# A change to a kernel

A Trainium2 kernel in Tile. Each change is traced through the code before it is run; then its result is given, and at the end why.

## The inputs

From the reference program:

~~~python
D_MODEL = 1024
BATCH = 1
SEQ = 1024
DEPTH = 2
DEC_BATCH = 8
DEC_SEQ = 1
PAST_LEN = 1024
PAGE_SIZE = 128
N_META = 16
HEAD_DIM = 64
ATT_WIDTH = D_MODEL // 2
ATT_HEADS = ATT_WIDTH // HEAD_DIM
ATT_KV_HEADS = ATT_HEADS // 4
KV_WIDTH = ATT_KV_HEADS * HEAD_DIM
WINDOW = 128
ATT_BLOCK = 128
ROPE_THETA = 10000.0
S5_WIDTH = D_MODEL // 4
S5_GROUP_CH = 16
S5_GROUPS = S5_WIDTH // S5_GROUP_CH
S5_STATE = 64
SSD_WIDTH = D_MODEL // 4
SSD_HEAD_DIM = 64
SSD_HEADS = SSD_WIDTH // SSD_HEAD_DIM
SSD_GROUPS = 2
SSD_STATE = 64
SSD_CONV = 4
SSD_CHUNK = 128
SSD_CONV_DIM = SSD_WIDTH + 2 * SSD_GROUPS * SSD_STATE
MIX_WIDTH = ATT_WIDTH + S5_WIDTH + SSD_WIDTH
N_IN = ATT_WIDTH + 2 * KV_WIDTH + S5_WIDTH + SSD_WIDTH + SSD_CONV_DIM + SSD_HEADS
FFN_HIDDEN = ((8 * D_MODEL + 3 * 256 - 1) // (3 * 256)) * 256
NORM_EPS = 1e-6
kernel_name = "hymba_swa_s5_ssd_decoder_step"
F32 = jnp.float32
_first_inputs = setup_inputs
_narrow_inputs = setup_inputs
~~~

The reference program's inputs, by name, type and shape:

~~~text
x_prompt: float32 [1, 1024, 1024]
x_sample: float32 [8, 1, 1024]
cache_k: float32 [2, 8, 128, 2, 64]
cache_v: float32 [2, 8, 128, 2, 64]
state_s5_re: float32 [2, 8, 16, 64]
state_s5_im: float32 [2, 8, 16, 64]
state_ssd_conv: float32 [2, 8, 3, 512]
state_ssd: float32 [2, 8, 4, 64, 64]
meta_tokens: float32 [16, 1024]
ln1_g: float32 [2, 1024]
w_in: float32 [2, 1024, 1796]
attn_sinks: float32 [2, 8]
attn_out_g: float32 [2, 512]
s5_a_re: float32 [2, 16, 64]
s5_a_im: float32 [2, 16, 64]
s5_log_dt: float32 [2, 16]
s5_b_re: float32 [2, 16, 64, 16]
s5_b_im: float32 [2, 16, 64, 16]
s5_c_re: float32 [2, 16, 16, 64]
s5_c_im: float32 [2, 16, 16, 64]
s5_d: float32 [2, 256]
s5_glu_w: float32 [2, 256, 256]
s5_glu_b: float32 [2, 256]
s5_out_g: float32 [2, 256]
ssd_conv_w: float32 [2, 4, 512]
ssd_conv_b: float32 [2, 512]
ssd_dt_bias: float32 [2, 4]
ssd_a_log: float32 [2, 4]
ssd_d: float32 [2, 4]
ssd_norm_g: float32 [2, 256]
w_out: float32 [2, 1024, 1024]
ln2_g: float32 [2, 1024]
w_gate: float32 [2, 1024, 2816]
w_up: float32 [2, 1024, 2816]
w_down: float32 [2, 2816, 1024]
lnf_g: float32 [1024]
~~~

## The kernel

This version passes the check below. Parts that the changes do not touch are left out, as marked.

~~~python
import math
from contextlib import ExitStack
import concourse.bass as bass
import concourse.tile as tile
from concourse import mybir
F32 = mybir.dt.float32
F32R = mybir.dt.float32r
BF16 = mybir.dt.bfloat16
AF = mybir.ActivationFunctionType
ALU = mybir.AluOpType
AX = mybir.AxisListType
PSUM = bass.MemoryType.PSUM
DRAM = bass.MemoryType.DRAM
D = 1024
NMETA = 16
SEQ = 1024
NDEC = 8
NTOK = NMETA + SEQ + NDEC
DEPTH = 2
FH = 2816
NHID = FH // 128
TH = (528, 520)
T0 = (0, 528)
NPR = (528, 512)
CH = (((0, 264), (264, 528)), ((0, 264), (264, 520)))
CHN = (((16, 272), (272, 528)), CH[1])
NK8 = (66, 64)
HGROUPS = ((0, 8), (8, 16), (16, 22))
EPS = 1e-6
MT = ["xs0", "xs1", "B", "C", "dt", "u0", "u1", "k", "v", "q0", "q1", "q2", "q3", "z0", "z1"]
def build(ctx, tc, A):
    nc = tc.nc
    V, S, G, PE = nc.vector, nc.scalar, nc.gpsimd, nc.tensor
    cst = ctx.enter_context(tc.tile_pool(name="cst", bufs=1))
    hlp = ctx.enter_context(tc.tile_pool(name="hlp", bufs=8))
    hhp = ctx.enter_context(tc.tile_pool(name="hhp", bufs=8))
    wp = ctx.enter_context(tc.tile_pool(name="wp", bufs=3))
    stp = ctx.enter_context(tc.tile_pool(name="stp", bufs=3))
    ftp = ctx.enter_context(tc.tile_pool(name="ftp", bufs=2))
    slp = ctx.enter_context(tc.tile_pool(name="slp", bufs=29))
    smp = ctx.enter_context(tc.tile_pool(name="smp", bufs=16))
    kvp = ctx.enter_context(tc.tile_pool(name="kvp", bufs=1))
    big = ctx.enter_context(tc.tile_pool(name="big", bufs=2, space=PSUM))
    mxp = ctx.enter_context(tc.tile_pool(name="mxp", bufs=6, space=PSUM))
    drp = ctx.enter_context(tc.tile_pool(name="drp", bufs=1, space=DRAM))
    uid = [0]
    def nm(s):
        uid[0] += 1
        return f"{s}_{uid[0]}"
    lend = {"from": "s", "half": None, "psum": "o"}
    PSB = {"o": 3, "a": 3}
    def slot():
        if lend["from"] == "hl":
            t = lend["half"]
            if t is not None:
                lend["half"] = None
                return t
            t = hlp.tile([128, 2, 528], F32R, tag="hl", name=nm("hs"))
            lend["half"] = t[:, 1].bitcast(F32)
            return t[:, 0].bitcast(F32)
        return slp.tile([128, 528], F32, tag="s", name=nm("s"))
    def together(*jobs):
        alive = list(jobs)
        while alive:
            for job in list(alive):
                g, lend["from"], lend["psum"] = job
                if next(g, job) is job:
                    alive.remove(job)
        lend.update({"from": "s", "half": None, "psum": "o"})
    def steps(g, n):
        for _ in range(n):
            next(g, None)
    def one_by_one(*jobs):
        for g in jobs:
            together((g, "s", "o"))
    def small():
        return smp.tile([128, 64], F32, tag="m" + lend["psum"], name=nm("m"), bufs=8)
    def pbig():
        return big.tile([128, 512], F32, tag="b", name=nm("pb"))
    def pmx():
        return mxp.tile([128, 512], F32, tag="x" + lend["psum"], name=nm("px"), bufs=PSB[lend["psum"]])
    def dram(shape, s):
        return drp.tile(shape, F32, tag=nm("d" + s), name=nm("d" + s))
    def const(shape, s, dt=F32):
        return cst.tile(shape, dt, tag=nm("c" + s), name=nm("c" + s))
    def load(out, in_):
        nc.sync.dma_start(out=out, in_=in_)
    evn = [0]
    def evac(out, in_):
        evn[0] += 1
        if evn[0] % 2:
            S.copy(out, in_)
        else:
            V.tensor_copy(out, in_)
    ident = const([128, 128], "id")
    tri = const([128, 128], "tri")
    kvsel = const([64, 128], "kvs")
    pk = const([128, A["pack"].shape[1]], "pack")
    identb = const([128, 128], "idb", BF16)
    maskb = const([128, 256], "mkb", BF16)
    ones = const([128, 128], "ones")
    V.memset(ones, 1.0)
    epst = const([128, 1], "eps")
    V.memset(epst, EPS)
    kz = const([128, 2, 656], "kz")
    hz = const([128, 2, 4, 2, 67], "hz")
    sz = const([128, 2, 8, 2, 8], "sz")
    for t in (kz, hz, sz):
        G.memset(t, 0.0)
    po = PACK_OFF
    def load_consts():
        load(ident, A["ident"])
        load(tri, A["tri"])
        load(kvsel, A["kvsel"])
        mf = slot()
        load(mf[:, 0:256], A["mask"])
        V.tensor_copy(identb, ident)
        V.tensor_copy(maskb, mf[:, 0:256])
    def par(name, l=None):
        o, n = po[name]
        if l is None:
            return pk[:, o:o + n]
        n //= DEPTH
        return pk[:, o + l * n:o + (l + 1) * n]
    x = [None, None]
    def load_x(hf):
        x[hf] = [slp.tile([128, 528], F32, tag="s", name=nm("x")) for k in range(8)]
        for c0, c1 in CH[hf]:
            for k in range(8):
                load(x[hf][k][:, c0:c1], A["xt"][k, :, T0[hf] + c0:T0[hf] + c1])
    def weights(src, nk):
        raw = wp.tile([128, 8, 128], F32, tag="wr", name=nm("wr"), bufs=2)
        with tc.high_priority(offset=3000):
            load(raw[:, 0:nk], src)
        wh = wp.tile([128, 8, 128], F32R, tag="wh", name=nm("wh"))
        S.copy(wh[:, 0:nk], raw[:, 0:nk])
        wl = wp.tile([128, 8, 128], F32R, tag="wl", name=nm("wl"))
        V.tensor_sub(wl[:, 0:nk], raw[:, 0:nk], wh[:, 0:nk].bitcast(F32))
        return wh, wl
    def split(dst, cols, src, view=None):
        h, l = dst[:, 0, cols], dst[:, 1, cols]
        if view is not None:
            h, l = view(h), view(l)
        S.copy(h, src)
        V.tensor_sub(l, src, h.bitcast(F32))
    def mm3(ps, w, acts, c0, c1):
        wh, wl = w
        n = len(acts)
        for k in range(n):
            ah, al = acts[k][:, 0, c0:c1], acts[k][:, 1, c0:c1]
            PE.matmul(ps, wh[:, k, :], ah, start=(k == 0), stop=False)
            PE.matmul(ps, wh[:, k, :], al, start=False, stop=False)
            PE.matmul(ps, wl[:, k, :], ah, start=False, stop=(k == n - 1))
    def rstd_of(tiles, c0, c1, nfeat, scale2, out=None):
        n = c1 - c0
        acc = None
        for t in tiles:
            sq = ftp.tile([128, 264], F32, tag="sq", name=nm("sq"), bufs=3)
            S.activation(sq[:, :n], t[:, c0:c1], AF.Square)
            if acc is None:
                acc = sq
            else:
                G.tensor_tensor(acc[:, :n], acc[:, :n], sq[:, :n], ALU.add)
        ps = pmx()
        PE.matmul(ps[:, :n], ones, acc[:, :n], start=True, stop=True)
        rs = ftp.tile([128, 264], F32, tag="rs", name=nm("rs")) if out is None else out
        S.activation(rs[:, :n], ps[:, :n], AF.Sqrt, bias=epst[:, 0:1], scale=scale2 / nfeat)
        V.reciprocal(rs[:, :n], rs[:, :n])
        return rs
    def norm_split(tiles, chunks, nfeat, gains, outs):
        for c0, c1 in chunks:
            n = c1 - c0
            rs = rstd_of(tiles, c0, c1, nfeat, 1.0)
            for i, t in enumerate(tiles):
                xn = ftp.tile([128, 264], F32, tag="xn", name=nm("xn"))
                V.scalar_tensor_tensor(xn[:, :n], t[:, c0:c1], gains[:, i:i + 1], rs[:, :n], ALU.mult, ALU.mult)
                split(outs[i], slice(c0, c1), xn[:, :n])
    def norm_inplace(tiles, chunks, nfeat, gains, scale2=1.0):
        for c0, c1 in chunks:
            n = c1 - c0
            rs = rstd_of(tiles, c0, c1, nfeat, scale2)
            for i, t in enumerate(tiles):
                V.scalar_tensor_tensor(t[:, c0:c1], t[:, c0:c1], gains[:, i:i + 1], rs[:, :n], ALU.mult, ALU.mult)
    def hl():
        return hlp.tile([128, 2, 528], F32R, tag="hl", name=nm("hl"))
    def hh():
        return hhp.tile([128, 2, 528], F32R, tag="hh", name=nm("hh"))
    def chunks_of(l, hf):
        return CH[hf] if l + 1 < DEPTH else CHN[hf]
    P = {}
    for l in range(DEPTH):
        for hf in range(2):
            T = TH[hf]
# ... lines 194 to 197 left out
            P[l, hf, "ud"] = dram([2, 128, NDEC], "ud")
            P[l, hf, "q"] = dram([4, 128, T], "q")
            P[l, hf, "mixa"] = dram([4, 128, T], "mixa")
            for j in range(4):
                P[l, hf, f"mix{j}"] = P[l, hf, "mixa"][j]
            for j in range(4, 8):
                P[l, hf, f"mix{j}"] = dram([128, T], "mix")
    def in_norm(l, hf, new):
        xn = [new() for _ in range(8)]
        g = par("ln1", l)
        rs = slot()
        for c0, c1 in CH[hf]:
            for k, t in enumerate(x[hf]):
                h, lo = xn[k][:, 0, c0:c1], xn[k][:, 1, c0:c1]
                S.activation(h, t[:, c0:c1], AF.Copy, scale=g[:, k:k + 1])
                V.scalar_tensor_tensor(lo, t[:, c0:c1], g[:, k:k + 1], h.bitcast(F32), ALU.mult, ALU.subtract)
            rstd_of(x[hf], c0, c1, D, 1.0, rs[:, c0:c1])
        return xn, rs
    def in_proj(l, hf, xr):
        xn, rs = xr
        T = TH[hf]
        nk = NK8[hf]
        for mi, name in enumerate(MT):
            w = weights(A["w_in"][l, mi], 8)
            st = stp.tile([128, 528], F32, tag="st", name=nm("st"))
            for c0, c1 in CH[hf]:
                n = c1 - c0
                ps = pbig()
                mm3(ps[:, :n], w, xn, c0, c1)
                if name == "dt":
                    V.tensor_mul(st[0:4, c0:c1], ps[0:4, :n], rs[0:4, c0:c1])
                elif name[0] == "u":
                    e = min(c1, NPR[hf])
                    sv = st[:, 0:8 * nk].rearrange("p (s k) -> p k s", s=8)
                    by8 = lambda t: t.rearrange("p (k s) -> p k s", s=8)
                    V.tensor_mul(sv[:, c0 // 8:e // 8, :], by8(ps[:, :e - c0]), by8(rs[:, c0:e]))
                    if e < c1:
                        V.tensor_mul(st[:, e:c1], ps[:, e - c0:n], rs[:, e:c1])
                else:
                    V.tensor_mul(st[:, c0:c1], ps[:, :n], rs[:, c0:c1])
            with tc.high_priority(offset=3000):
                if name == "dt":
                    load(P[l, hf, "dt"], st[0:4, :T])
                elif name[0] == "u":
                    load(P[l, hf, "u"][int(name[1])], st[:, :8 * nk])
                    if T > 8 * nk:
                        load(P[l, hf, "ud"][int(name[1])], st[:, 8 * nk:T])
                elif name[0] == "q":
                    load(P[l, hf, "q"][int(name[1])], st[:, :T])
                else:
                    load(P[l, hf, name], st[:, :T])
            yield
    S5 = {}
    def s5_prep(l):
# ... lines 252 to 254 left out
        def t8():
            cnt[0] += 1
            return sc[:, cnt[0] - 1, :]
        def mul(a, b, o=None):
            o = t8() if o is None else o
            V.tensor_mul(o, a, b)
            return o
        def add(a, b, o=None):
            o = t8() if o is None else o
            V.tensor_add(o, a, b)
            return o
        def sub(a, b, o=None):
            o = t8() if o is None else o
            V.tensor_sub(o, a, b)
            return o
        def ts(a, s1, s2, o0, o1, o=None):
            o = t8() if o is None else o
            V.tensor_scalar(o, a, s1, s2, o0, o1)
            return o
        def stt(a, s, b, o0, o1, o=None):
            o = t8() if o is None else o
            V.scalar_tensor_tensor(o, a, s, b, o0, o1)
            return o
        are, aim = par("are", l), par("aim", l)
        dt = t8()
        S.activation(dt, par("ldt", l), AF.Exp)
        mag = mul(dt, are)
        S.activation(mag, mag, AF.Exp)
# ... lines 283 to 287 left out
        c1 = 6.28125
# ... lines 289 to 296 left out
        def horner(cs):
            q = t8()
            V.tensor_scalar_mul(q, z, cs[-1])
            for c in cs[-2::-1]:
                V.scalar_tensor_tensor(q, q, c, z, ALU.add, ALU.mult)
            return q
# ... lines 303 to 311 left out
        pw = cst.tile([128, 2, 9, 8], F32, tag=f"pw{l}", name=f"pw{l}")
# ... lines 313 to 319 left out
        def cmul(ar, ai, br, bi, orr, oi):
            mul(ar, br, t1)
            mul(ai, bi, t2)
            sub(t1, t2, orr)
            mul(ar, bi, t1)
            mul(ai, br, t2)
            add(t1, t2, oi)
# ... lines 327 to 331 left out
        add(den, t1, den)
        V.reciprocal(den, den)
        xr = t8()
        V.tensor_scalar_add(xr, pr[1], -1.0)
# ... lines 336 to 352 left out
        def b16(t):
            return t.unsqueeze(2).to_broadcast([128, 8, 16])
# ... lines 355 to 391 left out
        r8 = cst.tile([128, 8], F32, tag=f"r8{l}", name=f"r8{l}")
# ... lines 393 to 424 left out
            def pb(e, t, n):
                return t[:, e, 0:n, p:p + 2].rearrange("p d a -> p a d").unsqueeze(2).to_broadcast([128, 2, 16, n])
            def cb_(t, n):
                return t[:, p:p + 2, :].unsqueeze(3).to_broadcast([128, 2, 16, n])
# ... lines 429 to 477 left out
    def s5(l, hf):
        tabs, tabr, dV, dW, dT, pw, r8 = S5[l]
        nk = NK8[hf]
        T = TH[hf]
# ... lines 482 to 487 left out
        if dec:
            s0 = kvp.tile([128, 2, 8, 8], F32, tag="s5st", name=nm("s5st"))
# ... lines 490 to 492 left out
            hn = kvp.tile([128, 2, 8, 8], F32, tag="s5hn", name=nm("s5hn"))
        car = kvp.tile([128, 2, 8], F32, tag=f"s5car{hf}", name=nm("s5car"))
        ys = []
        for r in range(2):
# ... lines 497 to 501 left out
            ut = kvp.tile([128, 8, 80], F32, tag="ut", name=nm("ut"))
# ... lines 503 to 514 left out
            def vmat(p, e, h):
                o = ((p % 2) * 2 + e) * 128 + 64 * h
                return vm[p // 2][:, o:o + 64]
# ... lines 518 to 525 left out
            C_, S_ = tcv[:, 0, :, 0:nk], tcv[:, 1, :, 0:nk]
# ... lines 527 to 596 left out
            if dec:
                yt2 = smp.tile([16, 8, 8], F32, tag="yd", name=nm("yd"), bufs=1)
# ... lines 599 to 625 left out
        Y = []
# ... lines 627 to 638 left out
        Z = [slot(), slot()]
# ... lines 640 to 651 left out
        norm_inplace(Z, chunks, 256, gg, scale2=1.0 / 16)
# ... lines 653 to 659 left out
    def ssd(l, hf):
        T, NP = TH[hf], NPR[hf]
# ... lines 662 to 666 left out
        if dec:
            cst8 = kvp.tile([128, 4, 8, 3], F32, tag="cst8", name=nm("cst8"))
# ... lines 669 to 709 left out
        sm5 = kvp.tile([128, 9, 20], F32, tag="ssds", name=nm("ssds"), bufs=2)
# ... lines 711 to 725 left out
        S.activation(e_, e_, AF.Exp, scale=-1.0)
# ... lines 727 to 764 left out
        for c0, nq, bi in blocks:
# ... lines 766 to 789 left out
            E = slot()
# ... lines 791 to 808 left out
            for t in range(2):
                py = pmx()
                for r in range(2):
                    o_ = py[64 * r:64 * r + 64, 0:nq]
                    PE.matmul(o_, xd_[0:nq, (2 * t + r) * 64:(2 * t + r) * 64 + 64],
                              E[0:nq, (2 * t + r) * nq:(2 * t + r + 1) * nq], start=True, stop=(hT is None))
                    if hT is not None:
                        PE.matmul(o_, hT[:, r, :], cz4[:, t, r, :], start=False, stop=True)
                V.scalar_tensor_tensor(yt[t][:, cols], X[t][:, cols], par("ssdd", l)[:, t:t + 1], py[:, 0:nq],
                                       ALU.mult, ALU.add)
            pst = pmx()
            for g in range(2):
                PE.matmul(pst[64 * g:64 * g + 64, 0:128], btok[:, 64 * g:64 * g + 64],
                          xd_[0:nq, 256 + 128 * g:256 + 128 * g + 128], start=True, stop=True)
            hN = kvp.tile([128, 2, 64], F32, tag="hT", name=nm("hT"), bufs=3)
            if hT is None:
                V.tensor_copy(hN.rearrange("p r d -> p (r d)"), pst[:, 0:128])
            else:
# ... lines 827 to 836 left out
        for t in range(2):
            zi, th = slot(), slot()
            load(zi[:, :T], P[l, hf, f"z{t}"])
            S.activation(th[:, :T], zi[:, :T], AF.Tanh, scale=0.5)
            V.scalar_tensor_tensor(zi[:, :T], th[:, :T], 1.0, zi[:, :T], ALU.add, ALU.mult)
            V.scalar_tensor_tensor(yt[t][:, :T], zi[:, :T], 0.5, yt[t][:, :T], ALU.mult, ALU.mult)
        norm_inplace(yt, CH[hf], 256, par("ssdg", l))
        for t in range(2):
            load(P[l, hf, f"mix{6 + t}"], yt[t][:, :T])
    def ssd_dec(l, X, Bt, Ct, dt, dA, yt):
        NP = NPR[1]
        pb = pmx()
        PE.transpose(pb[0:8, 0:128], Bt[:, NP:NP + 8], ident)
        PE.transpose(pb[0:8, 128:256], Ct[:, NP:NP + 8], ident)
        bc = smp.tile([8, 256], F32, tag="bc", name=nm("bc"), bufs=1)
        V.tensor_copy(bc, pb[0:8, 0:256])
        db = dram([8, 256], "bc")
        load(db, bc)
        dd = small()
        q = dd[0:8, 0:64].rearrange("p (a h t b) -> p a h t b", a=2, h=2, t=2)
        for a, src in ((0, dt), (1, dA)):
            for h in range(2):
                V.tensor_mul(q[:, a, h], src[0:8, 16:20].rearrange("p (t h) -> p h t", h=2)[:, h].unsqueeze(2)
                             .to_broadcast([8, 2, 8]), ident[0:8, 0:8].unsqueeze(1).to_broadcast([8, 2, 8]))
        pq = pmx()
        for h in range(2):
            for a in range(2):
                PE.matmul(pq[64 * h:64 * h + 64, 16 * a:16 * a + 16], ones[0:8, 0:64],
                          dd[0:8, (a * 2 + h) * 16:(a * 2 + h) * 16 + 16], start=True, stop=True)
        dx = small()
        S.activation(dx[:, 16:32], pq[:, 16:32], AF.Exp)
        for t in range(2):
            V.tensor_mul(dx[:, 8 * t:8 * t + 8], pq[:, 8 * t:8 * t + 8], X[t][:, NP:NP + 8])
        for t in range(2):
# ... lines 871 to 874 left out
            load(hs[:, 0:512], A["ssdst"][l, t])
            load(b3, db[:, 64 * t:64 * t + 64].unsqueeze(0).to_broadcast([128, 8, 64]))
            load(c3, db[:, 128 + 64 * t:128 + 64 * t + 64].unsqueeze(0).to_broadcast([128, 8, 64]))
            V.tensor_mul(h3, h3, dx[:, 16 + 8 * t:24 + 8 * t].unsqueeze(2).to_broadcast([128, 8, 64]))
            V.tensor_mul(b3, b3, dx[:, 8 * t:8 * t + 8].unsqueeze(2).to_broadcast([128, 8, 64]))
            V.tensor_add(h3, h3, b3)
            load(A["o_ssds"][l, t], hs[:, 0:512])
            V.tensor_mul(c3, c3, h3)
            ysum = small()
            V.tensor_reduce(ysum[:, 0:8], c3, axis=AX.X, op=ALU.add)
            V.scalar_tensor_tensor(yt[t][:, NP:NP + 8], X[t][:, NP:NP + 8], par("ssdd", l)[:, t:t + 1], ysum[:, 0:8],
                                   ALU.mult, ALU.add)
    kvprev = {}
    def rows32(dst, src, cols):
        for a in range(2):
            for s in range(2):
                d0, s0 = a * 64 + s * 32, a * 64 + (1 - s) * 32
                yield d0, s0
    def attn(l, hf):
        T, NP = TH[hf], NPR[hf]
# ... lines 895 to 918 left out
        for i in range(4):
            PE.transpose(pvt[:, 128 * i:128 * i + 128], vt[:, f0 + 128 * i:f0 + 128 * i + 128], ident)
        evac(vtok[:, 0:512], pvt)
        if hf == 0:
            vmeta = kvp.tile([16, 128], F32, tag="vmeta", name=nm("vmeta"))
            pvm = pmx()
            PE.transpose(pvm[0:16, 0:128], vt[:, 0:16], ident)
            V.tensor_copy(vmeta, pvm[0:16, 0:128])
            kp = kvp.tile([128, 256], F32, tag="kvprev", name=nm("kvprev"))
            for lo, hi, h in halves:
                G.tensor_copy(kp[lo:hi, 0:128], kz[lo:hi, h, 400:528])
            G.tensor_copy(kp[:, 128:256], vtok[:, 384:512])
            kvprev[l] = kp
        else:
            kn = small()
            for lo, hi, h in halves:
                load(A["o_kp"][l, lo:hi], kz[lo:hi, h, 128 + 384:128 + 512])
                G.tensor_copy(kn[lo:hi, 0:8], kz[lo:hi, h, 640:648])
            load(A["o_vp"][l], vt[:, 384:512])
            load(A["o_kn"][l], kn[:, 0:8])
            load(A["o_vn"][l], vt[:, 512:520])
        nsk = small()
        V.tensor_scalar_mul(nsk[:, 0:8], par("sink", l), -1.0)
        ss = kvp.tile([128, 528], F32, tag="rsa", name=nm("rsa"), bufs=2)
        def finish(o_, c0, n):
            ov = o_[:, 0:4 * n].rearrange("p (j t) -> p j t", j=4)
            load(P[l, hf, "mixa"][:, :, c0:c0 + n].rearrange("j p t -> p j t"), ov)
            sq = slot()
            S.activation(sq[:, 0:4 * n], o_[:, 0:4 * n], AF.Square)
            G.tensor_tensor(sq[:, 0:2 * n], sq[:, 0:2 * n], sq[:, 2 * n:4 * n], ALU.add)
            G.tensor_tensor(sq[:, 0:n], sq[:, 0:n], sq[:, n:2 * n], ALU.add)
            pss = pmx()
            PE.matmul(pss[:, 0:n], ones, sq[:, 0:n], start=True, stop=True)
            S.copy(ss[:, c0:c0 + n], pss[:, 0:n])
        def rope(c0, nq):
            qa, qb = slot(), slot()
            qav = qa[:, 0:4 * nq].rearrange("p (j t) -> p j t", j=4)
            qbv = qb[:, 0:4 * nq].rearrange("p (j t) -> p j t", j=4)
            load(qav, pq[:, :, c0:c0 + nq].rearrange("j p t -> p j t"))
            for d0, s0 in rows32(qb, pq, None):
                load(qbv[d0:d0 + 32], pq[:, s0:s0 + 32, c0:c0 + nq].rearrange("j p t -> p j t"))
            cb = cos[:, c0:c0 + nq].unsqueeze(1).to_broadcast([128, 4, nq])
            sb = sin[:, c0:c0 + nq].unsqueeze(1).to_broadcast([128, 4, nq])
            G.tensor_tensor(qav, qav, cb, ALU.mult)
            G.tensor_tensor(qbv, qbv, sb, ALU.mult)
            V.tensor_add(qav, qav, qbv)
            return qav
        def geometry(c0, nq, bi):
            if hf == 0 and c0 == 0:
                return 0, 0, 16, 128
            if hf == 0 and bi == 0:
                return 16, 0, 144, 112
            return 128, c0 - 128 + off, 256, 0
        nskv = nsk[:, 0:8].rearrange("p (v j) -> p j v", v=2)
        def scores(blk, qav, jp):
            c0, nq, bi = blk
            nb, k0, nkk, m0 = geometry(*blk)
            sm = small()
            mxx, nmx, den, es, rc = [sm[0:nq, 4 * i:4 * i + 4] for i in range(5)]
            v22 = lambda t: t.rearrange("p (j v) -> p j v", j=2)
            sk = nskv[0:nq, 2 * jp:2 * jp + 2, :]
            pss, ps_ = [], []
            for j2 in range(2):
                ps = pmx()
                psv = ps[0:nq, 0:2 * nkk].rearrange("p (h k) -> p h k", h=2)
                PE.matmul(psv, identb[0:nq, 0:nq], maskb[0:nq, m0:m0 + nkk].unsqueeze(1).to_broadcast([nq, 2, nkk]),
                          start=True, stop=False)
                PE.matmul(psv, qav[:, 2 * jp + j2, :], kz[:, :, k0:k0 + nkk], start=False, stop=True)
                V.tensor_reduce(mxx[:, 2 * j2:2 * j2 + 2], psv, axis=AX.X, op=ALU.max)
                pss.append(psv)
            V.scalar_tensor_tensor(v22(nmx), v22(mxx), -0.125, sk, ALU.mult, ALU.min)
            V.tensor_sub(v22(es), v22(nmx), sk)
            for j2 in range(2):
                p_ = slot()
                pv = p_[0:nq, 0:2 * nkk].rearrange("p (h k) -> p h k", h=2)
                for h in range(2):
                    j = 2 * j2 + h
                    S.activation(pv[:, h, :], pss[j2][:, h, :], AF.Exp, bias=nmx[:, j:j + 1], scale=0.125,
                                 accum_out=den[:, j:j + 1])
                ps_.append(pv)
            S.activation(es, es, AF.Exp)
            V.tensor_add(den, den, es)
            V.reciprocal(rc, den)
            for j in range(4):
                V.tensor_scalar_mul(ps_[j // 2][:, j % 2, :], ps_[j // 2][:, j % 2, :], rc[:, j:j + 1])
            return ps_
        def values(blk, ps_, jp, po_):
            c0, nq, bi = blk
            nb, k0, nkk, m0 = geometry(*blk)
            ptp = pmx() if nb else None
            ptc = pmx()
            for j2 in range(2):
                for kv in range(2):
                    o = (2 * kv + j2) * nq
                    pv = ps_[j2][:, kv, :]
                    if nb:
                        PE.transpose(ptp[0:nb, o:o + nq], pv[:, 0:nb], ident[0:nq, 0:nq])
                    PE.transpose(ptc[0:nq, o:o + nq], pv[:, nb:nb + nq], ident[0:nq, 0:nq])
            pc = slot()
            S.copy(pc[0:nq, 0:4 * nq], ptc[0:nq, 0:4 * nq])
            if nb:
                pp = slot()
                S.copy(pp[0:nb, 0:4 * nq], ptp[0:nb, 0:4 * nq])
            for kv in range(2):
                lo, hi = 64 * kv, 64 * kv + 64
                oo = po_[lo:hi, 2 * jp * nq:(2 * jp + 2) * nq]
                cs_ = slice(2 * kv * nq, (2 * kv + 2) * nq)
                if nb:
                    if nb == 16:
                        vpre = vmeta[:, lo:hi]
                    elif bi > 0:
                        vpre = vtok[:, (bi - 1) * 128 + lo:(bi - 1) * 128 + hi]
                    else:
                        vpre = kvprev[l][:, 128 + lo:128 + hi]
                    PE.matmul(oo, vpre, pp[0:nb, cs_], start=True, stop=False)
                vcur = vmeta[:, lo:hi] if nb == 0 else vtok[:, bi * 128 + lo:bi * 128 + hi]
                PE.matmul(oo, vcur, pc[0:nq, cs_], start=not nb, stop=True)
            if jp == 1:
                o_ = slot()
                evac(o_[:, 0:4 * nq], po_[:, 0:4 * nq])
                finish(o_, c0, nq)
# ... lines 1040 to 1046 left out
        for blk in blocks:
            qav = rope(blk[0], blk[1])
            po_ = None
            for jp in range(2):
                ps_ = scores(blk, qav, jp)
                if todo:
                    values(*todo.pop(0))
                if po_ is None:
                    po_ = pmx()
                todo.append((blk, ps_, jp, po_))
                yield
        while todo:
            values(*todo.pop(0))
        c0 = chunks_of(l, hf)[0][0]
        S.activation(ss[:, c0:T], ss[:, c0:T], AF.Sqrt, bias=epst[:, 0:1], scale=1.0 / 512)
        V.reciprocal(ss[:, c0:T], ss[:, c0:T])
        rs_att[l, hf] = ss
    def attn_dec(l, cos, sin, kn, vt, oT):
        NP = 512
        pq = P[l, 1, "q"]
        qd = smp.tile([128, 2, 4, 8], F32, tag="qd", name=nm("qd"), bufs=1)
        load(qd[:, 0], pq[:, :, NP:NP + 8].rearrange("j p t -> p j t"))
        for d0, s0 in rows32(qd, pq, None):
            load(qd[d0:d0 + 32, 1], pq[:, s0:s0 + 32, NP:NP + 8].rearrange("j p t -> p j t"))
        V.tensor_mul(qd[:, 0], qd[:, 0], cos[:, NP:NP + 8].unsqueeze(1).to_broadcast([128, 4, 8]))
        V.tensor_mul(qd[:, 1], qd[:, 1], sin[:, NP:NP + 8].unsqueeze(1).to_broadcast([128, 4, 8]))
        V.tensor_add(qd[:, 0], qd[:, 0], qd[:, 1])
        qz = small()
        V.memset(qz, 0.0)
        qzv = qz.rearrange("p (b v r) -> p b v r", b=8, v=2)
        for kv in range(2):
            lo, hi = 64 * kv, 64 * kv + 64
            V.tensor_copy(qzv[lo:hi, :, kv, :], qd[lo:hi, 0].rearrange("p r b -> p b r"))
        ps = pmx()
        for hb in range(2):
            kc = slot()
            load(kc[:, 0:512].rearrange("p (b k) -> p b k", b=4), A["ckt"][l, :, 4 * hb:4 * hb + 4, :])
            for b in range(4):
                PE.matmul(ps[:, (4 * hb + b) * 8:(4 * hb + b) * 8 + 8], kc[:, b * 128:b * 128 + 128],
                          qz[:, (4 * hb + b) * 8:(4 * hb + b) * 8 + 8], start=True, stop=True)
        st_ = small()
        V.tensor_copy(st_, ps[:, 0:64])
        pr_ = small()
        V.tensor_mul(pr_.rearrange("p (b x) -> p b x", b=8), qz.rearrange("p (b x) -> p b x", b=8),
                     kn.unsqueeze(2).to_broadcast([128, 8, 8]))
        p2 = pmx()
        PE.transpose(p2[0:64, 0:128], st_, ident)
        PE.matmul(p2[0:64, 128:129], pr_, ones[:, 0:1], start=True, stop=True)
        sm = small()
        mxx, nmx, den, es, rc, nsk = [sm[0:64, i:i + 1] for i in range(6)]
        V.tensor_scalar_mul(nsk, par("sinkd", l)[0:64], -1.0)
        V.tensor_reduce(mxx, p2[0:64, 0:129], axis=AX.X, op=ALU.max)
        V.scalar_tensor_tensor(nmx, mxx, -0.125, nsk, ALU.mult, ALU.min)
        pt = slot()
        S.activation(pt[0:64, 0:129], p2[0:64, 0:129], AF.Exp, bias=nmx, scale=0.125, accum_out=den)
        V.tensor_sub(es, nmx, nsk)
        S.activation(es, es, AF.Exp)
        V.tensor_add(den, den, es)
        V.reciprocal(rc, den)
        V.tensor_scalar_mul(pt[0:64, 0:129], pt[0:64, 0:129], rc)
        p3 = pmx()
        PE.transpose(p3[:, 0:64], pt[0:64, 0:128], ident[0:64, 0:64])
        pT = small()
        V.tensor_copy(pT, p3[:, 0:64])
        dg = small()
        V.tensor_scalar_mul(dg[0:64, :], ident[0:64, 0:64], pt[0:64, 128:129])
        p4 = pmx()
        PE.matmul(p4[:, 0:64], kvsel, dg[0:64, :], start=True, stop=True)
        p5 = pmx()
        for hb in range(2):
            vc = slot()
            load(vc[:, 0:512].rearrange("p (b k) -> p b k", b=4), A["cv"][l, 4 * hb:4 * hb + 4].rearrange("b k d -> k b d"))
            for b in range(4):
                PE.matmul(p5[:, (4 * hb + b) * 8:(4 * hb + b) * 8 + 8], vc[:, b * 128:b * 128 + 128],
                          pT[:, (4 * hb + b) * 8:(4 * hb + b) * 8 + 8], start=True, stop=True)
        on = small()
        onv = on.rearrange("p (b v r) -> p b v r", b=8, v=2)
        vn = vt[:, 512:520].unsqueeze(2).to_broadcast([128, 8, 8])
        V.tensor_mul(on.rearrange("p (b x) -> p b x", b=8), p4[:, 0:64].rearrange("p (b x) -> p b x", b=8), vn)
        p5v = p5[:, 0:64].rearrange("p (b v r) -> p b v r", b=8, v=2)
        for kv in range(2):
            lo, hi = 64 * kv, 64 * kv + 64
            V.tensor_add(oT[lo:hi].rearrange("p r b -> p b r"), p5v[lo:hi, :, kv, :], onv[lo:hi, :, kv, :])
    rs_att = {}
    def mixers(l, hf):
        one_by_one(ssd(l, hf), s5(l, hf))
        together((attn(l, hf), "s", "a"))
        return rs_att[l, hf]
    def out_proj(l, hf, rs):
        ch = chunks_of(l, hf)
        a, T = ch[0][0], TH[hf]
        mix = []
        for j in (4, 5, 6, 7, 0, 1, 2, 3):
            st = stp.tile([128, 528], F32, tag="st", name=nm("mo"))
            load(st[:, a:T], P[l, hf, f"mix{j}"][:, a:T])
            if j < 4:
                V.scalar_tensor_tensor(st[:, a:T], st[:, a:T], par("attg", l)[:, j:j + 1], rs[:, a:T], ALU.mult, ALU.mult)
            m = hl()
            split(m, slice(a, T), st[:, a:T])
            mix.append(m)
        for m in range(8):
            w = weights(A["w_out"][l, m], 8)
            for c0, c1 in ch:
                n = c1 - c0
                ps = pbig()
                mm3(ps[:, :n], w, mix, c0, c1)
                V.tensor_add(x[hf][m][:, c0:c1], x[hf][m][:, c0:c1], ps[:, :n])
    def ffn_norm(l, hf):
        xn = [hl() for _ in range(8)]
        norm_split(x[hf], chunks_of(l, hf), D, par("ln2", l), xn)
        return xn
    def ffn_up(l, hf, xn, grp):
        hs = []
        for i in range(*grp):
            wg = weights(A["w_gate"][l, i], 8)
            wu = weights(A["w_up"][l, i], 8)
            ht = hh()
            for c0, c1 in chunks_of(l, hf):
                n = c1 - c0
                pg, pu = pbig(), pbig()
                mm3(pg[:, :n], wg, xn, c0, c1)
                mm3(pu[:, :n], wu, xn, c0, c1)
                th = ftp.tile([128, 264], F32, tag="th", name=nm("th"))
                S.activation(th[:, :n], pg[:, :n], AF.Tanh, scale=0.5)
                V.scalar_tensor_tensor(th[:, :n], th[:, :n], 1.0, pg[:, :n], ALU.add, ALU.mult)
                V.scalar_tensor_tensor(th[:, :n], th[:, :n], 0.5, pu[:, :n], ALU.mult, ALU.mult)
                split(ht, slice(c0, c1), th[:, :n])
            hs.append(ht)
        return hs
    def ffn_down(l, hf, hs, grp):
        g0, g1 = grp
        for m in range(8):
            w = weights(A["w_down"][l, m, :, g0:g1, :], g1 - g0)
            for c0, c1 in chunks_of(l, hf):
                n = c1 - c0
                ps = pbig()
                mm3(ps[:, :n], w, hs, c0, c1)
                V.tensor_add(x[hf][m][:, c0:c1], x[hf][m][:, c0:c1], ps[:, :n])
    def ffn(l, hf, xn, between=None):
        for grp in HGROUPS:
            hs = ffn_up(l, hf, xn, grp)
            if between is not None and grp is HGROUPS[-1]:
                between()
            ffn_down(l, hf, hs, grp)
    def final(hf):
        for c0, c1 in CHN[hf]:
            n = c1 - c0
            rs = rstd_of(x[hf], c0, c1, D, 1.0)
            for i in range(8):
                V.scalar_tensor_tensor(x[hf][i][:, c0:c1], x[hf][i][:, c0:c1], par("lnf")[:, i:i + 1], rs[:, :n],
                                       ALU.mult, ALU.mult)
                load(A["o_y"][i, :, T0[hf] + c0:T0[hf] + c1], x[hf][i][:, c0:c1])
    load_x(0)
    load(pk, A["pack"])
    na = in_norm(0, 0, hl)
    load_consts()
    ip, prep = in_proj(0, 0, na), s5_prep(0)
    steps(ip, 2)
    load_x(1)
    steps(prep, 3)
    steps(ip, 3)
    sd = ssd(0, 0)
    steps(prep, 3)
    steps(ip, 3)
    nb = in_norm(0, 1, hh)
    steps(prep, 9)
    steps(ip, 9)
    together((s5(0, 0), "s", "o"),(attn(0, 0), "hl", "a"), (sd,"s","o"))
    ra = rs_att[0, 0]
    one_by_one(in_proj(0, 1, nb))
    load_x(0)
    out_proj(0, 0, ra)
    na = ffn_norm(0, 0)
    rb = mixers(0, 1)
    one_by_one(s5_prep(1))
    ffn(0, 0, na)
    load_x(1)
    out_proj(0, 1, rb)
    na = in_norm(1, 0, hh)
    one_by_one(in_proj(1, 0, na))
    nb = ffn_norm(0, 1)
    ra = mixers(1, 0)
    ffn(0, 1, nb)
    nb = in_norm(1, 1, hh)
    out_proj(1, 0, ra)
    one_by_one(in_proj(1, 1, nb))
    na = ffn_norm(1, 0)
    rb = mixers(1, 1)
    for l in range(DEPTH):
        load(A["o_ko"][l], A["ck"][l, :, 1:128, :])
        load(A["o_vo"][l], A["cv"][l, :, 1:128, :])
    late = []
    def between():
        out_proj(1, 1, rb)
        late.append(ffn_norm(1, 1))
    ffn(1, 0, na, between)
    final(0)
    ffn(1, 1, late[0])
    final(1)
PACK = [("ln1", 16), ("ln2", 16), ("lnf", 8), ("attg", 8), ("s5og", 4), ("ssdg", 4), ("glub", 4), ("s5d8", 32),
        ("cw", 32), ("cb", 8), ("dtb", 8), ("alog", 8), ("ssdd", 4), ("sink", 16), ("sinkd", 2),
        ("are", 16), ("aim", 16), ("ldt", 16)]
PACK_OFF = {}
_o = 0
for _n, _w in PACK:
    PACK_OFF[_n] = (_o, _w)
    _o += _w
NPACK = _o
_OUTS = {
# ... lines 1256 to 1262 left out
def _host(i):
# ... lines 1264 to 1278 left out
    def tiles(w, nm_):
        L, K_, M_ = w.shape
        return c(w.reshape(L, K_ // 128, 128, M_ // 128, 128).transpose(0, 3, 2, 1, 4))
# ... lines 1282 to 1288 left out
    P = {}
    def feat(a, n):
        return a.reshape(a.shape[0], n, 128).transpose(2, 0, 1)
    P["ln1"] = feat(i["ln1_g"], 8)
    P["ln2"] = feat(i["ln2_g"], 8)
    P["lnf"] = i["lnf_g"].reshape(8, 128).T
    P["attg"] = feat(i["attn_out_g"][:, hp], 4)
    P["s5og"] = feat(i["s5_out_g"], 2)
    P["ssdg"] = feat(i["ssd_norm_g"], 2)
# ... lines 1298 to 1307 left out
    sd = np.tile(i["attn_sinks"], (1, 16)).T
    P["sinkd"] = sd
    def gn(a):
        a = a.reshape((2, 8, 2, 64) + a.shape[3:])
        a = np.moveaxis(a, (2, 3), (0, 1))
        return a.reshape((128, 2, 8) + a.shape[4:])
# ... lines 1314 to 1318 left out
    r["s5bc"] = c(np.stack(bc, axis=2).transpose(1, 0, 2, 3, 4).reshape(2, 128, 512))
    r["pack"] = c(np.concatenate([np.reshape(P[n], (128, w)) for n, w in PACK], axis=1).astype(f))
    st = np.stack([i["state_s5_re"], i["state_s5_im"]], axis=1)
    st = st.reshape(2, 2, 8, 8, 2, 64).transpose(0, 4, 5, 1, 3, 2)
    r["s5st"] = c(st.reshape(2, 128, 2, 8, 8))
    r["cstate"] = c(i["state_ssd_conv"].reshape(2, 8, 3, 4, 128).transpose(0, 4, 3, 1, 2))
    ss = i["state_ssd"].reshape(2, 8, 2, 2, 64, 64).transpose(0, 2, 3, 4, 1, 5)
    r["ssdst"] = c(ss.reshape(2, 2, 128, 512))
    ck = i["cache_k"].reshape(2, 8, 128, 128)
    r["ck"] = c(ck)
    r["cv"] = c(i["cache_v"].reshape(2, 8, 128, 128))
    r["ckt"] = c(ck.transpose(0, 3, 1, 2))
    r["ident"] = np.eye(128, dtype=f)
    t = np.arange(128)
    r["tri"] = (t[:, None] <= t[None, :]).astype(f)
# ... lines 1334 to 1344 left out
def kernel(**inputs):
# ... lines 1346 to 1351 left out
    A = {}
    for name, a in arrays.items():
        A[name] = nc.dram_tensor(name, a.shape, mybir.dt.from_np(a.dtype), kind="ExternalInput").ap()
    for name, shape in _OUTS.items():
        A[name] = nc.dram_tensor(name, shape, F32, kind="ExternalOutput").ap()
    with tile.TileContext(nc, schedule_with_timeline_sim=True) as tc:
        with ExitStack() as ctx:
            build(ctx, tc, A)
    o = _run(nc, [arrays], core_ids=[0]).results[0]
# ... lines 1361 to 1364 left out
    def kvp_(a):
        return c(a.transpose(0, 2, 1).reshape(2, 1, 128, 2, 64))
    def kvs(old, new):
        new = new.transpose(0, 2, 1)[:, :, None, :]
        return np.concatenate([old, new], axis=2).reshape(2, 8, 128, 2, 64)
    def s5p(a):
        return c(a.reshape(2, 2, 64, 8).transpose(0, 3, 1, 2).reshape(2, 1, 16, 64))
    def s5s(a):
        return c(a.reshape(2, 2, 64, 8, 8).transpose(0, 4, 3, 1, 2).reshape(2, 8, 16, 64))
# ... lines 1374 to 1384 left out
~~~

## The check

Each version is built for the chip and then run in the instruction-level simulator with its race detector on. The run must end, and the outputs must be finite and agree with the reference within bounds. A version can fail by a data race, a semaphore race, a deadlock, NaN or inf, wrong values, a read of memory that it has not written, or a refusal by the build. The simulator fills memory that was never written with NaN and refuses most reads of bytes that still belong to an earlier tile. Tile gives a tile its slot at its first write; tiles of one tag take their slots in the order in which the code first writes them, while other ready work may be reordered; a deadlock over slots is found when the kernel is built. The race detector takes semaphore waits and drains, with what follows from them, as order. Queue order serves between TensorE's matmuls and transposes, except in the row-tile case below; on another engine it does not order a compute instruction's write after an earlier compute instruction's read, whatever the distance. It also counts as data races, when nothing orders them, two engines on one PSUM bank and 32-partition quadrant, reads included; two matmuls from different row tiles of one tiling mode into one bank and quadrant; and two Pool instructions in which different Q7 cores both read or both write the same 16 partitions, the cores being counted from each operand's start partition. A wait on an engine's compute instruction covers its earlier compute instructions. Most reads of SBUF or PSUM bytes last written under another tensor's name are refused, padding included.

## Change 1, to the kernel above

~~~diff
--- before.py
+++ after.py
@@ -109,7 +109,6 @@
         G.memset(t, 0.0)
     po = PACK_OFF
     def load_consts():
-        load(ident, A["ident"])
         load(tri, A["tri"])
         load(kvsel, A["kvsel"])
         mf = slot()
@@ -155,24 +154,39 @@
         n = c1 - c0
         acc = None
         for t in tiles:
-            sq = ftp.tile([128, 264], F32, tag="sq", name=nm("sq"), bufs=3)
-            S.activation(sq[:, :n], t[:, c0:c1], AF.Square)
-            if acc is None:
-                acc = sq
-            else:
-                G.tensor_tensor(acc[:, :n], acc[:, :n], sq[:, :n], ALU.add)
+            acc = add_square(acc, t[:, c0:c1], n)
+        return rstd_sum(acc, n, scale2 / nfeat, out)
+    def add_square(acc, t, n):
+        sq = ftp.tile([128, 264], F32, tag="sq", name=nm("sq"), bufs=3)
+        S.activation(sq[:, :n], t, AF.Square)
+        if acc is None:
+            return sq
+        G.tensor_tensor(acc[:, :n], acc[:, :n], sq[:, :n], ALU.add)
+        return acc
+    def rstd_sum(acc, n, scale, out=None):
+        rs = ftp.tile([128, 264], F32, tag="rs", name=nm("rs")) if out is None else out
+        S.copy(rs[:, :n], rstd_rows(acc, n, scale))
+        return rs
+    def rstd_rows(acc, n, scale):
+        nb = -(-n // 128)
+        w = n // nb
         ps = pmx()
-        PE.matmul(ps[:, :n], ones, acc[:, :n], start=True, stop=True)
-        rs = ftp.tile([128, 264], F32, tag="rs", name=nm("rs")) if out is None else out
-        S.activation(rs[:, :n], ps[:, :n], AF.Sqrt, bias=epst[:, 0:1], scale=scale2 / nfeat)
-        V.reciprocal(rs[:, :n], rs[:, :n])
-        return rs
+        for j in range(nb):
+            PE.matmul(ps[0:w, 504 + j:505 + j], acc[:, j * w:j * w + w], ones[:, 0:1], start=True, stop=True)
+        sm = small()[0:w, 0:nb]
+        S.activation(sm, ps[0:w, 504:504 + nb], AF.Sqrt, bias=epst[0:w, 0:1], scale=scale)
+        V.reciprocal(sm, sm)
+        dg = ftp.tile([128, 264], F32, tag="dg", name=nm("dg"))
+        V.tensor_mul(dg[0:w, :n].rearrange("p (j q) -> p j q", j=nb), ident[0:w, 0:w].unsqueeze(1).to_broadcast([w, nb, w]),
+                     sm.unsqueeze(2).to_broadcast([w, nb, w]))
+        PE.matmul(ps[:, :n], ones[0:w, :], dg[0:w, :n], start=True, stop=True)
+        return ps[:, :n]
     def norm_split(tiles, chunks, nfeat, gains, outs):
         for c0, c1 in chunks:
             n = c1 - c0
             rs = rstd_of(tiles, c0, c1, nfeat, 1.0)
             for i, t in enumerate(tiles):
-                xn = ftp.tile([128, 264], F32, tag="xn", name=nm("xn"))
+                xn = ftp.tile([128, 264], F32, tag="xn", name=nm("xn"), bufs=4)
                 V.scalar_tensor_tensor(xn[:, :n], t[:, c0:c1], gains[:, i:i + 1], rs[:, :n], ALU.mult, ALU.mult)
                 split(outs[i], slice(c0, c1), xn[:, :n])
     def norm_inplace(tiles, chunks, nfeat, gains, scale2=1.0):
@@ -207,11 +221,13 @@
         g = par("ln1", l)
         rs = slot()
         for c0, c1 in CH[hf]:
+            acc = None
             for k, t in enumerate(x[hf]):
                 h, lo = xn[k][:, 0, c0:c1], xn[k][:, 1, c0:c1]
                 S.activation(h, t[:, c0:c1], AF.Copy, scale=g[:, k:k + 1])
                 V.scalar_tensor_tensor(lo, t[:, c0:c1], g[:, k:k + 1], h.bitcast(F32), ALU.mult, ALU.subtract)
-            rstd_of(x[hf], c0, c1, D, 1.0, rs[:, c0:c1])
+                acc = add_square(acc, t[:, c0:c1], c1 - c0)
+            rstd_sum(acc, c1 - c0, 1.0 / D, rs[:, c0:c1])
         return xn, rs
     def in_proj(l, hf, xr):
         xn, rs = xr
@@ -939,17 +955,16 @@
             load(A["o_vn"][l], vt[:, 512:520])
         nsk = small()
         V.tensor_scalar_mul(nsk[:, 0:8], par("sink", l), -1.0)
-        ss = kvp.tile([128, 528], F32, tag="rsa", name=nm("rsa"), bufs=2)
         def finish(o_, c0, n):
             ov = o_[:, 0:4 * n].rearrange("p (j t) -> p j t", j=4)
-            load(P[l, hf, "mixa"][:, :, c0:c0 + n].rearrange("j p t -> p j t"), ov)
             sq = slot()
             S.activation(sq[:, 0:4 * n], o_[:, 0:4 * n], AF.Square)
             G.tensor_tensor(sq[:, 0:2 * n], sq[:, 0:2 * n], sq[:, 2 * n:4 * n], ALU.add)
             G.tensor_tensor(sq[:, 0:n], sq[:, 0:n], sq[:, n:2 * n], ALU.add)
-            pss = pmx()
-            PE.matmul(pss[:, 0:n], ones, sq[:, 0:n], start=True, stop=True)
-            S.copy(ss[:, c0:c0 + n], pss[:, 0:n])
+            rs = rstd_rows(sq, n, 1.0 / 512)
+            for j in range(4):
+                V.scalar_tensor_tensor(ov[:, j], ov[:, j], par("attg", l)[:, j:j + 1], rs, ALU.mult, ALU.mult)
+            load(P[l, hf, "mixa"][:, :, c0:c0 + n].rearrange("j p t -> p j t"), ov)
         def rope(c0, nq):
             qa, qb = slot(), slot()
             qav = qa[:, 0:4 * nq].rearrange("p (j t) -> p j t", j=4)
@@ -1057,10 +1072,6 @@
                 yield
         while todo:
             values(*todo.pop(0))
-        c0 = chunks_of(l, hf)[0][0]
-        S.activation(ss[:, c0:T], ss[:, c0:T], AF.Sqrt, bias=epst[:, 0:1], scale=1.0 / 512)
-        V.reciprocal(ss[:, c0:T], ss[:, c0:T])
-        rs_att[l, hf] = ss
     def attn_dec(l, cos, sin, kn, vt, oT):
         NP = 512
         pq = P[l, 1, "q"]
@@ -1127,20 +1138,16 @@
         for kv in range(2):
             lo, hi = 64 * kv, 64 * kv + 64
             V.tensor_add(oT[lo:hi].rearrange("p r b -> p b r"), p5v[lo:hi, :, kv, :], onv[lo:hi, :, kv, :])
-    rs_att = {}
     def mixers(l, hf):
         one_by_one(ssd(l, hf), s5(l, hf))
         together((attn(l, hf), "s", "a"))
-        return rs_att[l, hf]
-    def out_proj(l, hf, rs):
+    def out_proj(l, hf):
         ch = chunks_of(l, hf)
         a, T = ch[0][0], TH[hf]
         mix = []
         for j in (4, 5, 6, 7, 0, 1, 2, 3):
             st = stp.tile([128, 528], F32, tag="st", name=nm("mo"))
             load(st[:, a:T], P[l, hf, f"mix{j}"][:, a:T])
-            if j < 4:
-                V.scalar_tensor_tensor(st[:, a:T], st[:, a:T], par("attg", l)[:, j:j + 1], rs[:, a:T], ALU.mult, ALU.mult)
             m = hl()
             split(m, slice(a, T), st[:, a:T])
             mix.append(m)
@@ -1166,11 +1173,12 @@
                 pg, pu = pbig(), pbig()
                 mm3(pg[:, :n], wg, xn, c0, c1)
                 mm3(pu[:, :n], wu, xn, c0, c1)
-                th = ftp.tile([128, 264], F32, tag="th", name=nm("th"))
-                S.activation(th[:, :n], pg[:, :n], AF.Tanh, scale=0.5)
-                V.scalar_tensor_tensor(th[:, :n], th[:, :n], 1.0, pg[:, :n], ALU.add, ALU.mult)
-                V.scalar_tensor_tensor(th[:, :n], th[:, :n], 0.5, pu[:, :n], ALU.mult, ALU.mult)
-                split(ht, slice(c0, c1), th[:, :n])
+                with tc.high_priority(offset=3000):
+                    th = ftp.tile([128, 264], F32, tag="th", name=nm("th"))
+                    S.activation(th[:, :n], pg[:, :n], AF.Tanh, scale=0.5)
+                    V.scalar_tensor_tensor(th[:, :n], th[:, :n], 1.0, pg[:, :n], ALU.add, ALU.mult)
+                    V.scalar_tensor_tensor(th[:, :n], th[:, :n], 0.5, pu[:, :n], ALU.mult, ALU.mult)
+                    split(ht, slice(c0, c1), th[:, :n])
             hs.append(ht)
         return hs
     def ffn_down(l, hf, hs, grp):
@@ -1196,8 +1204,9 @@
                 V.scalar_tensor_tensor(x[hf][i][:, c0:c1], x[hf][i][:, c0:c1], par("lnf")[:, i:i + 1], rs[:, :n],
                                        ALU.mult, ALU.mult)
                 load(A["o_y"][i, :, T0[hf] + c0:T0[hf] + c1], x[hf][i][:, c0:c1])
+    load(pk, A["pack"])
+    load(ident, A["ident"])
     load_x(0)
-    load(pk, A["pack"])
     na = in_norm(0, 0, hl)
     load_consts()
     ip, prep = in_proj(0, 0, na), s5_prep(0)
@@ -1212,32 +1221,31 @@
     steps(prep, 9)
     steps(ip, 9)
     together((s5(0, 0), "s", "o"),(attn(0, 0), "hl", "a"), (sd,"s","o"))
-    ra = rs_att[0, 0]
     one_by_one(in_proj(0, 1, nb))
     load_x(0)
-    out_proj(0, 0, ra)
+    out_proj(0, 0)
     na = ffn_norm(0, 0)
-    rb = mixers(0, 1)
+    mixers(0, 1)
     one_by_one(s5_prep(1))
     ffn(0, 0, na)
     load_x(1)
-    out_proj(0, 1, rb)
+    out_proj(0, 1)
     na = in_norm(1, 0, hh)
     one_by_one(in_proj(1, 0, na))
     nb = ffn_norm(0, 1)
-    ra = mixers(1, 0)
+    mixers(1, 0)
     ffn(0, 1, nb)
     nb = in_norm(1, 1, hh)
-    out_proj(1, 0, ra)
+    out_proj(1, 0)
     one_by_one(in_proj(1, 1, nb))
     na = ffn_norm(1, 0)
-    rb = mixers(1, 1)
+    mixers(1, 1)
     for l in range(DEPTH):
         load(A["o_ko"][l], A["ck"][l, :, 1:128, :])
         load(A["o_vo"][l], A["cv"][l, :, 1:128, :])
     late = []
     def between():
-        out_proj(1, 1, rb)
+        out_proj(1, 1)
         late.append(ffn_norm(1, 1))
     ffn(1, 0, na, between)
     final(0)
~~~

### Trace

1. The hunks in order.
- `load_consts` loses `load(ident, ...)`.
- `rstd_of` is split into `add_square` (tag "sq", bufs 3), `rstd_sum` (tag "rs") and `rstd_rows`. The last uses one `pmx()` bank, one `small()` and a new tag "dg" of `[128, 264]`.
- "xn" in `norm_split` goes to bufs=4.
- `in_norm` interleaves the squares with the splits.
- `attn` loses "rsa", and `finish` scales `ov` before storing it. The closing Sqrt and reciprocal and `rs_att` go.
- `mixers` and `out_proj` lose `rs` and the multiply by `attg`.
- `ffn_up` puts the `th` chain in `high_priority`.
- `pk` and `ident` are loaded ahead of `load_x(0)`.

2. Moved load: who writes `ident` before its first read? `load(ident, A["ident"])` now precedes `load_x(0)` and `in_norm(0, 0, hl)`, whose `rstd_rows` is the first reader. `V.tensor_copy(identb, ident)` still follows in `load_consts`. `pk` also precedes `par("ln1", l)`. `ones` and `epst` are memset at the top. All four constants have writers first.

3. Shapes in `rstd_rows`: do `nb` and `w` cover `n`? For n=264, `nb`=3 and w=88, and 3·88=264. For n=256 they are 2 and 128; for n=128, 1 and 128; for n=16, 1 and 16; for an 8-token decode call, 1 and 8. No printed chunk leaves a remainder: CH gives 264, 264, 264, 256 and CHN gives 256, 256 for the first half. The chunk list that `s5` hands to `norm_inplace` is left out. `dg[0:w, :n]` is therefore written in full before `PE.matmul(ps[:, :n], ones[0:w, :], dg[0:w, :n], ...)` reads it.

4. Values, n=264. Matmul j computes `acc[:, 88j:88j+88].T @ ones[:, 0:1]`, a `[88, 1]` column of token sums in column 504+j. Sqrt with scale and eps, then reciprocal, give `sm[q, j]`. `dg[p, j, q] = ident[p, q]·sm[p, j]`, so the ones matmul over 88 rows gives `sm[q, j]` on all 128 partitions at column 88j+q. That is the former broadcast rstd. The other terms are exact zeros as long as `sm` is finite, and eps keeps it so.

5. PSUM: the bank is 512 columns and the last used is 506, beyond n ≤ 264, so the areas are disjoint. Does `start=True` on j=1 destroy column 504? The Trainium skill says `first_mm` clears the written-bits of the bank's quadrants, not the data; no matmul here accumulates onto another. The columns survive. The closing matmul also clears bits only, and nothing adds later.

6. Bank conflict: can the closing PE write meet the ScalarE read of columns 504 on? The matmul reads `dg`, which VectorE writes from `sm`, which comes from the activation that reads PSUM. The semaphores along that data chain order it, and Tile also serialises same-bank pairs from two engines. The later readers, `S.copy` or the four `scalar_tensor_tensor`, need the matmul's result and so wait for it. The two TensorE shapes (K=128, then K=w) start at partition 0, and the chain stands between them, so row tiles cannot overlap.

7. Operand legality. The activation's output, bias and input all cover partitions 0..w. The `tensor_mul` has two SBUF inputs, both starting at partition 0; its broadcast form is the one that `ssd_dec` uses with `ident`. In `finish`, `rs` is PSUM and `ov[:, j]` SBUF, with a `[128, 1]` gain: one PSUM tensor input, which VectorE may take. Pool receives only SBUF. The N=1 fp32 matmul has 4-byte PSUM output. No operand breaks a rule.

8. Space: "dg" adds 2·1056 = 2112 bytes per partition, "xn" adds 2·1056 = 2112, and removing "rsa" frees 2·2112 = 4224. Net growth is 0 bytes, with each size a multiple of 32. PSUM tags and counts are unchanged.

9. Slots, "x" tags with 3 banks. In `attn`, in code order, `po_` is held while `scores` takes two, then `ptp` and `ptc` take theirs. `finish` opens its bank after `evac` has read `po_`. It is released after the fourth `scalar_tensor_tensor`, and nothing between needs another "xa" slot. The "o" side holds one bank through `S.copy`. Does holding the bank across `sm` and `dg` form a cycle? Each `dg` is consumed by the next instruction, so in code order at most one is live against 2 slots, across the interleaved generators too, as no yield lies inside `rstd_rows`.

10. Slots, `small()` with 8 per tag. In "ma", `nsk` is held until the last `scores`; `kn` only in the second half. `sm` of `scores` is finished inside `scores`. `attn_dec` takes seven (`qz`, `st_`, `pr_`, `sm`, `pT`, `dg`, `on`), not all live at once, with `st_` and `pr_` done before `sm`. Its call site is left out, but its printed body has no `finish`, so the new `small()` does not fall among those seven. The count stays under 8.

11. "sq" with 3 slots in `in_norm`: `acc` holds one, and each further square is released by its Pool add. For the second chunk the first `acc` is freed by the three matmuls of `rstd_sum`, emitted before it. First trip, middle trip and last all need at most two live, so this closes as well.

12. `finish` ordering: the Square reads `o_`, then `ov[:, j]` is written in place, then the DMA stores it. Tile records the write after read and the DMA's read after write. `sq[:, 0:n]` is complete after the second Pool add, and matmul j=0 reads exactly `acc[:, 0:n]`.

13. Removed waits: the old Sqrt/reciprocal over `ss` and its consumer in `out_proj` vanish together. `mixa` now holds scaled values, j paired with `par("attg", l)[:, j:j + 1]` as before, so scaling happens once. No printed line still reads `ss` or `rs_att`; every `out_proj` call drops its third argument. `attn` lines 895 to 918 and 1040 to 1046 are unseen and untouched by the diff.

14. `high_priority` in `ffn_up`: can the early chain take an `hh` slot out of turn? First writes of one tag keep code order, and the chain becomes ready only after `mm3` of `pg` and `pu`. The "b" tag keeps `ffn_down`'s banks ahead of the next group's. Groups take 8, 8 and 6 `hh` tiles, each released by an earlier `ffn_down`, whose own instructions need no later `th`. No circular wait results.

15. Weighing: no fault was reached. The riskiest new access is the shared bank in `rstd_rows`, read by ScalarE at columns 504 on and then overwritten at 0..n by TensorE. The line that closes it is `PE.matmul(ps[:, :n], ones[0:w, :], dg[0:w, :n], ...)`, whose operand depends on that read. What remains open is scheduling under the new priority and the unprinted lines. The forecast is a pass.

Verdict before the run: it passes the check (chance of passing: 87 in 100).

### Result

The version passed the check.

## Why change 1 passed

A near version read memory that it had not written, or went out of bounds:

~~~text
RuntimeError: Attempt to read data for sbuf tensor cid_2_90 (id: 6) accessed memory that's uninitialized
~~~

From that version to this one (the hunks that bear on the fault; 5 others are left out):

~~~diff
--- before.py
+++ after.py
@@ -110,5 +110,4 @@
     po = PACK_OFF
     def load_consts():
-        load(ident, A["ident"])
         load(tri, A["tri"])
         load(kvsel, A["kvsel"])
@@ -1201,4 +1206,5 @@
                 load(A["o_y"][i, :, T0[hf] + c0:T0[hf] + c1], x[hf][i][:, c0:c1])
     load(pk, A["pack"])
+    load(ident, A["ident"])
     load_x(0)
     na = in_norm(0, 0, hl)
~~~

The place most easily broken is the first read of `ident`. In the kernel before the change, `rstd_of` needed only `ones` and `epst`, both memset at the top, and `in_norm` did not touch `ident`; loading it in `load_consts`, after `na = in_norm(0, 0, hl)`, was early enough. `rstd_rows` now multiplies by `ident[0:w, 0:w]` in `V.tensor_mul(dg[0:w, :n]...`, and `in_norm(0, 0, hl)` calls it through `rstd_sum` before `load_consts()` is called.

The line that keeps this right is `load(ident, A["ident"])` placed before `load_x(0)`. Tile derives the DMA-to-read dependency from that earlier write.

The near version still loaded `ident` inside `load_consts`; its `rstd_rows` is not printed, but no hunk shown changes that function. Its message names `cid_2_90`: `const([128, 128], "id")` calls `nm` twice and is the first call of it, so the tag is `cid_1` and the name `cid_2`, which is `ident`. The message gives no instruction; that `tensor_mul` is the likely reader, being the first in code order. The deciding rule, no read of unwritten memory, comes from the check and the message; the order of write and read comes from the code.

The reuse of one bank at columns 504 on also holds: the closing matmul needs `dg`, which depends on the ScalarE read.

On a chip. No chip run of this version is shown, and a pass in the simulator leaves that open.

The trace in hindsight. The forecast was right. Step 2 decided it: it asked who writes `ident` first and closed with the moved load, exactly the line that the near version lacked. Step 15 named the shared PSUM bank as riskiest instead; steps 5 and 6 close that soundly.

Step 14 is false in "the chain becomes ready only after `mm3` of `pg` and `pu`": the Tanh and the first `scalar_tensor_tensor` read only `pg`, and only the second one needs `pu`. The same step's "each released by an earlier `ffn_down`" does not hold for the first group of the first three `ffn` calls: there the `hh` slots were last taken by an `in_norm(..., hh)` and are released by the `in_proj` that reads those tiles. Its conclusion depends on neither, since that `in_proj` also comes earlier in the code.

The "8-token decode call" in step 3 and the call site in step 10 rest on left-out lines. The pass settles the doubts left open in step 15, scheduling under the new priority and the unprinted lines, for the simulator only.

To carry over. When a helper that runs early gains a new constant operand, find that constant's load and check that the code issues it before the helper's first call, since a constant loaded later was safe only while nothing earlier read it.
